# A change to a kernel

A Trainium2 kernel in raw Bass. Each change is traced through the code before it is run; then its result is given, and at the end why.

## The inputs

From the reference program:

~~~python
D_MODEL = 1024
BATCH = 1
SEQ = 512
DEPTH = 1
DEC_BATCH = 8
DEC_SEQ = 4
PAST_LEN = 1024
PAGE_SIZE = 128
HEAD_DIM = 64
N_HEADS = 8
KV_HEADS = 2
HPG = N_HEADS // KV_HEADS
ATTN_WIDTH = N_HEADS * HEAD_DIM
KV_WIDTH = KV_HEADS * HEAD_DIM
ROT_DIM = HEAD_DIM // 4
ROT_HALF = ROT_DIM // 2
ROPE_THETA = 500000.0
CMP_BLOCK = 32
CMP_STRIDE = 16
CMP_HIDDEN = 128
SEL_BLOCK = 64
TOP_N = 16
N_INIT_BLOCKS = 1
N_LOCAL_BLOCKS = 2
WINDOW = 512
QBLK = 128
GMLP_GROUPS = 4
CHUNK = 128
GMLP_GROUP_WIDTH = 128
GMLP_WIDTH = GMLP_GROUPS * GMLP_GROUP_WIDTH
N_BRANCH = 2
IN_WIDTH = ATTN_WIDTH + 6 * KV_WIDTH + 3 * N_HEADS + ATTN_WIDTH + 3 * GMLP_WIDTH + N_BRANCH * D_MODEL
NEG = -1e30
BIG = 1e30
EPS = 1e-6
kernel_name = 'nsa_gmlp_gated_hybrid_step'
~~~

The reference program's inputs, by name, type and shape:

~~~text
x_prompt: float32 [1, 512, 1024]
x_sample: float32 [8, 4, 1024]
cache_k_cmp: float32 [1, 80, 128, 2, 64]
cache_v_cmp: float32 [1, 80, 128, 2, 64]
cache_k_sel: float32 [1, 80, 128, 2, 64]
cache_v_sel: float32 [1, 80, 128, 2, 64]
cache_k_win: float32 [1, 8, 512, 2, 64]
cache_v_win: float32 [1, 8, 512, 2, 64]
page_table: int32 [8, 8]
norm_g: float32 [1, 1024]
w_in: float32 [1, 1024, 5400]
cmp_k_w1: float32 [1, 2048, 128]
cmp_k_b1: float32 [1, 128]
cmp_k_w2: float32 [1, 128, 64]
cmp_k_b2: float32 [1, 64]
cmp_v_w1: float32 [1, 2048, 128]
cmp_v_b1: float32 [1, 128]
cmp_v_w2: float32 [1, 128, 64]
cmp_v_b2: float32 [1, 64]
v_norm_g: float32 [1, 512]
v_norm_b: float32 [1, 512]
w_spatial: float32 [1, 4, 128, 128]
b_spatial: float32 [1, 4, 128]
w_pa: float32 [1, 512, 1024]
w_pb: float32 [1, 512, 1024]
w_o: float32 [1, 1024, 1024]
final_g: float32 [1024]
~~~

## The kernel

This version passes the check below. Parts that the changes do not touch are left out, as marked.

~~~python
from contextlib import ExitStack
import numpy as np
import concourse.bass as bass
from concourse import mybir
F32 = mybir.dt.float32
F32R = mybir.dt.float32r
I32 = mybir.dt.int32
U32 = mybir.dt.uint32
ALU = mybir.AluOpType
ACT = mybir.ActivationFunctionType
AX = mybir.AxisListType.X
P = 128
D = 1024
KD = D // P
TP, NB, TQ = 512, 8, 4
TS = NB * TQ
T = TP + TS
NT = TP // P
HALF = T // 2
G, J, H, DH = 2, 4, 8, 64
PAST, PAGE = 1024, 128
NCS = (PAST + TQ - 32) // 16 + 1
NCP = (TP - 32) // 16 + 1
NSEL = PAST // 64 + 1
QB = 4
NQ = NB // QB
NEG = -1e30
EPS = 1e-6
SCALE = DH ** -0.5
ROT = 16
THETA = 500000.0
C_Q, C_KCMP, C_KSEL, C_KWIN, C_GL, C_ZA, C_U, C_V, C_ZB, C_R = 0, 512, 768, 1024, 1280, 1304, 1816, 2328, 2840, 3352
SW = 280
SLOTS = [("B0", "tm", C_KCMP, 256), ("B1", "tm", C_KSEL, 256), ("C0", "tm", C_KWIN, 280),
# ... lines 35 to 42 left out
SLOT = {s[0]: n for n, s in enumerate(SLOTS)}
NRAW = 3
LAST_TILES = [4, 0, 1, 2, 3]
CONSTS = {}
def _layout(items):
    at = 0
    for name, width in items:
        CONSTS[name] = (at, at + width)
        at += width
    return at
NC_CONST = _layout([("ident", 128), ("causal", 512), ("cos_tok", 5 * ROT), ("sin_tok", 5 * ROT), ("cos_blk", NCS),
# ... lines 54 to 56 left out
def constants():
    c = np.zeros((P, NC_CONST), np.float32)
    def put(name, a):
        a = np.asarray(a, np.float32)
        c[:a.shape[0], CONSTS[name][0]:CONSTS[name][0] + a.shape[1]] = a
# ... lines 62 to 68 left out
    for i in range(5):
        pos = (i * P + p if i < NT else PAST + p % TQ).astype(np.float32)
        ang = pos[:, None] * inv[None]
        cos[:, i], sin[:, i] = np.tile(np.cos(ang), (1, 2)), np.tile(np.sin(ang), (1, 2))
# ... lines 73 to 77 left out
    put("cos_blk", np.tile(cb, (2, 1)))
    put("sin_blk", np.tile(sb, (2, 1)))
# ... lines 80 to 94 left out
    put("block_no", np.tile(np.arange(1, 15), (P, 1)))
# ... lines 96 to 99 left out
PARAMS = {}
def _params(items):
    at = 0
    for name, width in items:
        PARAMS[name] = (at, at + width)
        at += width
    return at
N_PARAM = _params([("norm_g", D), ("v_g", 512), ("v_b", 512), ("b_sp", 512), ("w2k", DH), ("w2kr", DH), ("w2v", DH),
                   ("b1k", 1), ("b1v", 1), ("b2k", 1), ("b2kr", 1), ("b2v", P)])
def plan():
    order, groups = [], []
    for s, (name, kind, _, _) in enumerate(SLOTS):
        if kind in ("tm", "wo"):
            groups += [("main", s, i, 0) for i in (range(NT + 1) if kind == "tm" else LAST_TILES)]
        elif kind == "tr":
            groups += [("main", s, a, hf) for a in range(2) for hf in range(2)]
        else:
            groups += [("main", s, a, hf, y) for a in range(2) for hf in range(2) for y in range(2)]
    state = {"n": 0}
    def main(count):
        for _ in range(count):
            if state["n"] >= len(groups):
                return
            g = groups[state["n"]]
            order.append(g)
            state["n"] += 1
            first = next(n for n, x in enumerate(groups) if x[1] == g[1])
            at = state["n"] - 1 - first
            if 1 <= g[1] < len(SLOTS) - 1 and at < 2:
                order.append(("split", g[1] + 1, at))
    order += [("norm", 0), ("split", 0, 0), ("hT", 0), ("split", 0, 1), ("norm", 1)]
    for i in range(NT + 1):
        if i < NT:
            order += [("hT", i + 1)]
        main(1)
        if i + 2 <= NT:
            order += [("norm", i + 2)]
        if i < 2:
            order += [("split", 1, i)]
    order += [("out_cmp",), ("wsT",)]
    main(5)
    order += [("rope", 0)]
    main(3)
    order += [("kT", 0)]
    main(2)
    order += [("rope", 1), ("gates",)]
    main(3)
    order += [("kT", 1), ("kTs",), ("wbd",)]
    main(3)
    order += [("gr",)]
    main(4)
    order += [("rope", 2)]
    main(3)
    order += [("qT", i) for i in range(NT)] + [("qTs",)]
    between = [(0, 1, 1, 1), (1, 1, 1, 1), (), (0, 0, 0, 1), (0, 1, 0, 1), ()]
    for c in range(6):
        for n in range(8 if c % 3 < 2 else 1):
            order += [("xt", c, n)]
            if n % 2:
                if c == 3 and n == 7:
                    order += [("sp", i) for i in range(NT + 1)] + [("load_w1v",)]
                main(between[c][n // 2])
                if c == 1:
                    order += [("ln", n // 2)]
            if c == 3 and n < 4:
                order += [("ln2", n + 1)]
            if c and n == (1 if c % 3 < 2 else 0):
                order += [("kc", c - 1)]
        if c == 2:
            order += [("ln", 4), ("lnr",), ("ln2", 0)]
        if c == 5:
            main(1)
        order += [("hid", c)]
    main(1)
    order += [("kc", 5)]
    for q in range(NQ):
        for b in range(QB * q, QB * q + QB):
            order += [("qkT", b)]
            main(1)
            order += [("qkS", b)]
        order += [("s_max", q)]
        main(1)
        order += [("s_turn", q)]
        main(1 - q)
        order += [("s_imp", q)]
        main(2 - q)
        order += [("s_exp", q)]
        main(2 - q)
        order += [("s_scale", q)]
        main(1)
        order += [("s_pv", q), ("s_out", q)]
    assert state["n"] <= 59
    units = [(i, g, y) for i in range(NT) for g in range(G) for y in range(2)]
    limit = 35 + 8 + 16 + 16 + 10
    pending = []
    def products(keep):
        while len(pending) > keep:
            order.append(pending.pop(0))
    def turn_unit(u):
        for kt in range(units[u][0] + 1):
            order.append(("pt", u, kt))
            pending.append(("pp", u, kt))
            products(2)
    order += [("cs", 0)]
    for u, (i, g, y) in enumerate(units):
        n = u % 4
        order += [("ps", u)]
        if u:
            order += [("pn", u - 1)]
        else:
            main(1)
            order += [("cn", 0)]
        main(min(1, limit - state["n"]))
        if n == 1:
            order += [("cv", i, 0), ("cv", i, 1)]
        if u:
            turn_unit(u - 1)
        if n == 0:
            order += [("ct", i, 0), ("ct", i, 1)]
        order += [("px", u)]
        if n == 0:
            products(0)
            order += [("oz", i - 1)] if i else []
        if n == 1 and i < NT - 1:
            order += [("cs", i + 1)]
        if n == 3 and i < NT - 1:
            order += [("cn", i + 1)]
    order += [("pn", len(units) - 1)]
    main(min(1, limit - state["n"]))
    turn_unit(len(units) - 1)
    products(0)
    order += [("oz", NT - 1)]
    for k in range(8):
        main(1)
        order += [("zs", k)]
    first_p = next(n for n, x in enumerate(groups) if SLOTS[x[1]][0] == "P0")
    main(first_p - state["n"])
    last = None
    while state["n"] < len(groups):
        s = groups[state["n"]]
        main(1)
        if last:
            order.append(last)
        last = None
        if len(s) == 5:
            if s[4]:
                last = ("mlo", 2 * (s[1] - SLOT["P0"]) + s[2], s[3])
            if s == ("main", SLOT["P3"], 1, 1, 1):
                order += [last, ("load_x",)]
                last = None
        elif s[1] == SLOT["WO3"]:
            last = ("fin", s[2])
    order.append(last)
    return order, units
ORDER, UNITS = plan()
MAIN = [s for s in ORDER if s[0] == "main"]
MAIN_AT = {s: n for n, s in enumerate(MAIN)}
def freed_by(s):
    if SLOTS[s[1]][1] in ("wp", "wo") or SLOTS[s[1]][0][0] == "Z":
        return "dve"
    return "act"
def t_uses(s):
    kind = s[0]
    if kind == "hT":
        return ["dve", "dve"]
    if kind in ("wsT", "wbd", "kT", "kTs", "qTs", "gr", "sp", "s_turn", "s_imp", "s_out", "cs"):
# ... lines 266 to 279 left out
T_USE, T_AT = [], {}
for _s in ORDER:
    T_AT[_s] = len(T_USE)
    T_USE += t_uses(_s)
RING = 3
LOADS = [(w, b) for w in ("kc", "vc") for b in list(range(NB)) + ["p"]] + \
        [(w, b) for b in range(NB) for w in ("ks", "kw")]
LOAD_AT = {x: n for n, x in enumerate(LOADS)}
PT_AT = {}
for _s in ORDER:
    if _s[0] in ("ct", "pt"):
        PT_AT[_s] = len(PT_AT)
NPT = 4
def part(c):
    return ("kc" if c < 3 else "vc"), c % 3
def load_freed(n):
    w, b = LOADS[n - RING]
    if w in ("ks", "kw"):
        return T_AT[("qkT", b)] + (2 if w == "ks" else 3)
    c = (0 if w == "kc" else 3) + (2 if b == "p" else b // QB)
    return T_AT[("xt", c, 0 if b == "p" else 2 * (b % QB) + 1)] + 1
def raw_count(r):
    two = lambda n: SLOTS[n // 2][0].startswith("ZA") or (SLOTS[n // 2][1] == "wp" and n % 2 == 0)
    return sum(32 if two(n) else 16 for n in range(r % NRAW, r + 1, NRAW))
def slot_used(sl):
    return max(n for n, x in enumerate(MAIN) if x[1] == sl) + 1
def hid_count(c):
    return [0, 2, 4, 5, 7, 9, 10][c]
FN_AT = {x: n for n, x in enumerate(x for x in MAIN if SLOTS[x[1]][0][0] in "UZ")}
ROPE_STEPS = [12, 24, 48]
N_OUT = 11
def nsa_gmlp_layer(nc, x_p, x_s, ck_cmp, cv_cmp, ck_sel, cv_sel, ck_win, cv_win, pages, w_in, w1k, w1v, w_sp,
                   w_pa, w_pb, w_o, final_g, params, consts, outs):
    (y_p, y_s, pk_cmp, pv_cmp, pk_sel, pv_sel, pk_win, pv_win,
     sk_cmp, sv_cmp, sk_sel, sv_sel, sk_win, sv_win, s_chunk) = outs
    ctx = ExitStack()
    with ctx:
        def sb(name, shape, dt=F32):
            return ctx.enter_context(nc.sbuf_tensor(name, shape, dt))
        def sem(name):
            return ctx.enter_context(nc.semaphore(name))
# ... lines 321 to 323 left out
        sg = sb("sg", [P, 4, T])
        za = sb("za", [P, 4, T])
        cst = sb("cst", [P, NC_CONST])
        prm = sb("prm", [P, N_PARAM])
        wsT = sb("wsT", [P, 4, P])
        w_bd = sb("w_bd", [TS, 4, TS])
# ... lines 330 to 342 left out
        penalty_sb = sb("penalty", [P, P])
        pages_sb = sb("pages_sb", [P, NB], I32)
        rows_sb = sb("rows_sb", [P, NB], U32)
        at0 = nc.sbuf_base
        arena = sb("arena", [P, 19200])
        def placed(name, col, shape, dt=F32):
            return nc.alloc_sbuf_tensor_at(name, shape, dt, offset=at0 + 4 * col)
        qT = placed("qT", 0, [P, J, TP])
        k_pad = placed("k_pad", 2048, [P, 2, G, TP])
        v_tok = placed("v_tok", 4096, [P, 2, NT + 1, P])
        U = placed("U", 5376, [P, 13824])
        x_hi, x_lo = placed("x_hi", 0, [P, 8, T], F32R), placed("x_lo", 4352, [P, 8, T], F32R)
        def cs(name, rows=P):
            return cst[0:rows, CONSTS[name][0]:CONSTS[name][1]]
        def pm(name, rows=P):
            return prm[0:rows, PARAMS[name][0]:PARAMS[name][1]]
        ident = cs("ident")
        penalty = penalty_sb[:, :]
        x_in = U[:, 0:5120].rearrange("p (i c) -> p i c", i=5)
        junk = U[:, 5120:6144]
        kq = U[:, 0:5120].rearrange("p (i c) -> p i c", i=5)
        vg = U[:, 5120:7680].rearrange("p (i c) -> p i c", i=5)
        ws_raw = U[:, 7680:8192].rearrange("p (g s) -> p g s", g=4)
        ring = U[:, 8192:11264].rearrange("p (r c) -> p r c", r=RING)
        w1_at = [U[:, 11264:13312].rearrange("p (j n) -> p j n", j=16), U[:, 4096:6144].rearrange("p (j n) -> p j n", j=16)]
        xt = U[:, 0:4096].rearrange("p (q g m) -> p q g m", q=4, g=G)
        xtp = U[:, 0:512].rearrange("p (q g m) -> p q g m", q=4, g=G)
        hid = U[:, 13312:13312 + 504].rearrange("p (g n) -> p g n", g=G)
        t1, t2 = U[:, 7680:7680 + 252], U[:, 7936:7936 + 252]
        rt = U[:, 13312:13824]
        vs = U[:, 0:4096].rearrange("p (b s d) -> p b s d", b=QB, s=8)
        vw = U[:, 4096:6144].rearrange("p (b s d) -> p b s d", b=QB, s=4)
        kt_s = U[:, 6144:7168]
        kt_w = U[:, 7168:7680]
        ptr = [U[:, 7680:8192], U[:, 12928:13440]]
        pts = U[:, 13440:13824]
        ps = U[:, 11264:12928]
        SEL, WIN, CMP = 0, 1056, 1600
        pb = U[:, 0:4096].rearrange("p (b j k) -> p b j k", b=2, j=J)
        ptb = U[:, 4096:6144].rearrange("p (r n) -> p r n", r=NPT)
        cp = U[:, 6144:6144 + J * G * NCP]
        sig = U[:, 5120:13824].rearrange("p (n t) -> p n t", t=T)
        def sig_at(b, d):
            n = 3 + 8 * b + d
            return sig[:, n if n < 16 else n - 16, :]
        xr = U[:, 0:5120].rearrange("p (i c) -> p i c", i=5)
        bank = [ctx.enter_context(nc.psum_tensor(n, [P, 512], F32)) for n in ("m0", "m1", "t0", "t1", "s0", "s1", "s2", "o")]
        M, TB, S, O = bank[0:2], bank[2:4], bank[4:7], bank[7]
        x_loaded = [sem(f"x_loaded{n}") for n in range(NT + 1)]
        norm_g_loaded, ident_loaded, const_loaded, small_loaded = (sem("norm_g_loaded"), sem("ident_loaded"),
                                                                   sem("const_loaded"), sem("small_loaded"))
        raw_loaded = [sem(f"raw_loaded{n}") for n in range(NRAW)]
        w1_loaded = [sem("w1k_loaded"), sem("w1v_loaded")]
        ring_loaded = [sem(f"ring_loaded{n}") for n in range(RING)]
        v_loaded = sem("v_loaded")
        xr_loaded = [sem(f"xr_loaded{n}") for n in range(NT + 1)]
        x_split, x_lo_done, fg_loaded = sem("x_split"), sem("x_lo_done"), sem("fg_loaded")
        out_done, cmp_out = sem("out_done"), sem("cmp_out")
        win_out, y_out = sem("win_out"), sem("y_out")
        rows_ready, ws_masked, rope_step = sem("rows_ready"), sem("ws_masked"), sem("rope_step")
# ... lines 403 to 408 left out
        t_done, t_act, t_dve = sem("t_done"), sem("t_act"), sem("t_dve")
        gl_tanh, gate_ready = sem("gl_tanh"), sem("gate_ready")
        var_ready, std_ready, vn_ready = sem("var_ready"), sem("std_ready"), sem("vn_ready")
        wsT_ready, kT_ready, new_ready, qbd_ready = sem("wsT_ready"), sem("kT_ready"), sem("new_ready"), sem("qbd_ready")
        wbd_ready = sem("wbd_ready")
# ... lines 414 to 426 left out
        def count(which, upto, engine):
            return sum(1 for e in which[:upto] if e == engine)
        main_by = [freed_by(s) for s in MAIN]
        def wait_main_bank(eng, n):
            if n >= 2:
                e = main_by[n - 2]
                eng.wait_ge(main_act if e == "act" else main_dve, count(main_by, n - 1, e))
        def wait_t_bank(eng, t):
            if t >= 2:
                e = T_USE[t - 2]
                eng.wait_ge(t_act if e == "act" else t_dve, count(T_USE, t - 1, e))
        def wait_evacuated(eng, t):
            e = T_USE[t]
            eng.wait_ge(t_act if e == "act" else t_dve, count(T_USE, t + 1, e))
        def wait_main_read(eng, s):
            n = MAIN_AT[s]
            e = main_by[n]
            eng.wait_ge(main_act if e == "act" else main_dve, count(main_by, n + 1, e))
        def wait_tmp_read(eng, k):
            s = list(FN_AT)[k]
            if SLOTS[s[1]][0].startswith("ZA"):
                wait_main_read(eng, s)
            else:
                eng.wait_ge(mix_fn, k + 1 - (8 if k >= 16 else 0))
        def tok(i):
            return slice(i * P, (i + 1) * P) if i < NT else slice(TP, T)
        def n_sp(i):
            return P if i < NT else TS
        def split_parts(sl, hf, r, w):
            ks = slice(4 * hf, 4 * hf + 4)
            hi, lo, x = w_hi[:, sl % 2, ks, 0:w], w_lo[:, sl % 2, ks, 0:w], raw[:, r, :, 0:w]
            if not SLOTS[sl][0].startswith("ZA"):
                return [(hi, lo, x)]
            xs = x.rearrange("p k (g j d) -> p k g j d", g=G, j=2)
            return [(*(a[:, :, j * P:(j + 1) * P].rearrange("p k (g d) -> p k g d", g=G) for a in (hi, lo)), xs[:, :, :, j, :])
                    for j in range(2)]
        def xt_parts(c, n, tb):
            if c % 3 == 2:
                return [(xtp[64 * r:64 * r + 64, :, g, :], tb[64 * g:64 * g + 64, 256 * r:256 * r + 256].rearrange("p (q m) -> p q m", q=4))
                        for r in range(2) for g in range(G)]
            b, r = divmod(n, 2)
            return [(xt[64 * r:64 * r + 64, :, g, b * P:(b + 1) * P], tb[64 * g:64 * g + 64, :].rearrange("p (q m) -> p q m", q=4))
                    for g in range(G)]
        def last_of(name):
            return ("main", SLOT[name], NT, 0)
# ... lines 472 to 475 left out
        def _(sp):
            def load_raw(r):
                s, hf = divmod(r, 2)
                if s >= len(SLOTS):
                    return
                name, kind, c0, w = SLOTS[s]
                if r >= NRAW:
                    sp.wait_ge(lo_done, r - NRAW + 1)
                dst = raw[:, r % NRAW, :, 0:w]
                ks = slice(4 * hf, 4 * hf + 4)
                if name.startswith("ZA"):
                    n = int(name[2])
                    for g in range(G):
                        a = c0 + g * 256 + n * 128
                        sp.dma_start(raw[:, r % NRAW, :, g * 128:g * 128 + 128],
                                     w_dram[:, ks, a:a + 128]).then_inc(raw_loaded[r % NRAW], 16)
                elif kind == "wp" and hf == 0:
                    for g in range(G):
                        sp.dma_start(raw[64 * g:64 * g + 64, r % NRAW, :, 0:w],
                                     w_pa.rearrange("(g k d) n -> g d k n", g=G, k=J)[g, :, :, c0:c0 + w]).then_inc(raw_loaded[r % NRAW], 16)
                elif kind == "wp":
                    sp.dma_start(dst, w_pb.rearrange("(k p) n -> p k n", p=P)[:, :, c0:c0 + w]).then_inc(raw_loaded[r % NRAW], 16)
                elif kind == "wo":
                    sp.dma_start(dst, wo_dram[:, ks, c0:c0 + w]).then_inc(raw_loaded[r % NRAW], 16)
                else:
                    sp.dma_start(dst, w_dram[:, ks, c0:c0 + w]).then_inc(raw_loaded[r % NRAW], 16)
            def load_x(i):
                sp.dma_start(x_in[0:n_sp(i), i, :], x_p[tok(i), :] if i < NT else x_s).then_inc(x_loaded[i], 16)
            load_x(0)
            sp.dma_start(pm("norm_g"), params[:, 0:D]).then_inc(norm_g_loaded, 16)
            sp.dma_start(ident, consts[:, 0:P]).then_inc(ident_loaded, 16)
            load_raw(0)
            load_raw(1)
            load_x(1)
            load_x(2)
            load_raw(2)
            load_x(3)
            load_x(4)
            sp.dma_start(prm[:, D:N_PARAM], params[:, D:N_PARAM]).then_inc(const_loaded, 16)
            sp.dma_start(cst[:, P:NC_CONST], consts[:, P:NC_CONST]).then_inc(const_loaded, 16)
            sp.dma_start(pages_sb[:, :], pages).then_inc(small_loaded, 16)
            sp.dma_start(ws_raw, w_sp).then_inc(small_loaded, 16)
            sp.dma_start(w1_at[0], w1k.rearrange("(j p) n -> p j n", p=P)).then_inc(w1_loaded[0], 16)
            n_win = 0
            for s in ORDER:
                if s[0] == "split":
                    load_raw(2 * s[1] + s[2] + NRAW)
                elif s == ("load_w1v",):
                    sp.wait_ge(vn_ready, NT + 1)
                    sp.wait_ge(t_done, T_AT[("sp", NT)] + 1)
                    sp.wait_ge(out_done, 16 * N_OUT)
                    sp.dma_start(w1_at[1], w1v.rearrange("(j p) n -> p j n", p=P)).then_inc(w1_loaded[1], 16)
                elif s[0] == "xt" and s[2] == 0 and s[1] % 3 < 2:
                    for b in range(2 * n_win, 2 * n_win + 2):
                        sp.dma_start(sk_win[b, 0:512 - TQ, :], ck_win[b, TQ:512, :]).then_inc(win_out, 16)
                        sp.dma_start(sv_win[b, 0:512 - TQ, :], cv_win[b, TQ:512, :]).then_inc(win_out, 16)
                    n_win += 1
                elif s[0] == "oz" and s[1] == NT - 1:
                    sp.wait_ge(pt_used, len(PT_AT))
                    sp.dma_start(xr[96:128, NT, :], x_s).then_inc(xr_loaded[NT], 16)
                    sp.dma_start(pm("norm_g"), final_g).then_inc(fg_loaded, 16)
                elif s[0] == "load_x":
                    sp.wait_ge(main_done, MAIN_AT[("main", SLOT["P3"], 1, 1, 1)] + 1)
                    for i in range(NT):
                        sp.dma_start(xr[:, i, :], x_p[tok(i), :]).then_inc(xr_loaded[i], 16)
                elif s[0] == "fin":
                    i = s[1]
                    for n in range(2):
                        sp.wait_ge(f_out, 2 * LAST_TILES.index(i) + n + 1)
# ... lines 545 to 550 left out
            sp.wait_ge(win_out, 16 * 2 * NB)
            sp.wait_ge(out_done, 16 * N_OUT)
            sp.wait_ge(cmp_out, 32)
        @block.gpsimd
        def _(pool):
# ... lines 556 to 558 left out
            pool.memset(st[:, 64:80], 0.0).then_inc(pads_zero, 1)
            pool.wait_ge(small_loaded, 32)
            pool.affine_select(out=ws_raw, in_=ws_raw, compare_op=ALU.is_ge, fill=0.0, base=0,
                               pattern=[[0, 4], [-1, P]], channel_multiplier=1).then_inc(ws_masked, 1)
            steps = [0]
            def rope(x, cos, sin, a, b):
                pool.tensor_tensor(a, x, cos, ALU.mult).then_inc(rope_step, 1)
                pool.tensor_tensor(b, x, sin, ALU.mult).then_inc(rope_step, 1)
                steps[0] += 2
                pool.wait_ge(rope_step, steps[0])
                nd = len(a.shape)
                lo, hi = (slice(None),) * (nd - 1) + (slice(0, 8),), (slice(None),) * (nd - 1) + (slice(8, 16),)
                pool.tensor_tensor(x[lo], a[lo], b[hi], ALU.subtract).then_inc(rope_step, 1)
                pool.tensor_tensor(x[hi], a[hi], b[lo], ALU.add).then_inc(rope_step, 1)
                steps[0] += 2
                pool.wait_ge(rope_step, steps[0])
            def rope_all(c0, heads):
                cos = cs("cos_tok").rearrange("p (i r) -> p i r", i=5)
                sin = cs("sin_tok").rearrange("p (i r) -> p i r", i=5)
                for rows, i0, i1 in [(P, 0, 2), (P, 2, 4), (TS, NT, NT + 1)]:
                    n = i1 - i0
                    for h0 in range(0, heads, 4):
                        hn = min(4, heads - h0)
                        a, b = (rt[0:rows, o:o + n * hn * ROT].rearrange("p (i h r) -> p i h r", i=n, h=hn) for o in (0, 256))
                        x = kq[0:rows, i0:i1, c0 + h0 * DH:c0 + (h0 + hn) * DH].rearrange("p i (h d) -> p i h d", h=hn)[:, :, :, 0:ROT]
                        shape = [rows, n, hn, ROT]
                        rope(x, cos[0:rows, i0:i1, :].unsqueeze(2).broadcast_to(shape),
                             sin[0:rows, i0:i1, :].unsqueeze(2).broadcast_to(shape), a, b)
            def store(dst_p, dst_s, src_p, src_s, done):
                pool.dma_start(dst_p.rearrange("(i p) c -> p i c", p=P), src_p).then_inc(done, 16)
                pool.dma_start(dst_s, src_s).then_inc(out_done, 16)
            def load(n):
                w, b = LOADS[n]
# ... lines 592 to 605 left out
            def load_upto(n):
                while loaded[0] < min(n, len(LOADS)):
                    load(loaded[0])
                    loaded[0] += 1
            new_rows = lambda d: d[:, 512 - TQ:512, :]
            for s in ORDER:
# ... lines 612 to 631 left out
                elif s == ("ln2", NT):
                    pool.wait_ge(vn_ready, NT + 1)
                    pool.dma_start(s_chunk, vg[0:TS, NT, :]).then_inc(out_done, 16)
                elif s[0] == "xt" and s[2] % 2 == 0:
                    w, c = part(s[1])
# ... lines 637 to 651 left out
        def _(act):
            for s in ORDER:
# ... lines 654 to 745 left out
                elif kind == "xt" and T_USE[t] == "act":
# ... lines 747 to 750 left out
                    if n == 1 and c == 0:
                        act.wait_ge(out_done, 16 * (N_OUT - 1))
                        act.wait_ge(cmp_out, 32)
                    for dst, src in xt_parts(c, n, TB[t % 2]):
# ... lines 755 to 770 left out
                elif kind == "qkT":
                    b = s[1]
                    for k, dst in ((0, kt_s[:, 0:512]), (2, kt_w)):
# ... lines 774 to 776 left out
                        else:
                            act.wait_ge(out_done, 16 * N_OUT)
                        nc.scalar.copy(dst, TB[(t + k) % 2][:, :]).then_inc(t_act, 1)
                elif kind == "s_max":
# ... lines 781 to 819 left out
                elif kind == "zs":
                    k = s[1]
                    if k == 0:
                        act.wait_ge(pt_used, len(PT_AT))
                        act.wait_ge(mix_ready, NT)
                    if k == 4:
                        act.wait_ge(mix_fn, 16)
                    nc.scalar.copy(x_hi[:, k, :], (za if k < 4 else sg)[:, k % 4, :]).then_inc(x_split, 1)
                elif kind == "main" and s[4]:
                    dt, hf = 2 * (s[1] - SLOT["P0"]) + s[2], s[3]
                    act.wait_ge(m_sum, 2 * dt + hf + 1)
# ... lines 831 to 838 left out
        def _(dve):
            v = nc.vector
            steps = [0]
            def seq(ins):
                steps[0] += 1
                ins.then_inc(dve_step, 1)
                dve.wait_ge(dve_step, steps[0])
            def inverse_root(root, x, a):
                seq(v.reciprocal(root, root))
                seq(v.tensor_tensor(a, root, root, ALU.mult))
                seq(v.tensor_tensor(a, a, x, ALU.mult))
                seq(v.tensor_scalar(a, a, -0.5, 1.5, ALU.mult, ALU.add))
                seq(v.tensor_tensor(root, root, a, ALU.mult))
            for s in ORDER:
                kind = s[0]
                t = T_AT[s]
                if kind == "norm":
                    i = s[1]
                    r = n_sp(i)
                    if i == 0:
                        v.memset(st[:, 0:30], 1.0).then_inc(st_ready, 1)
                        dve.wait_ge(norm_g_loaded, 16)
                    dve.wait_ge(ssq_ready, i + 1)
                    v.tensor_scalar(st[0:r, 5 + i:6 + i], st[0:r, i:i + 1], 1.0 / D, EPS, ALU.mult, ALU.add).then_inc(root_in, 1)
                    dve.wait_ge(root_done, i + 1)
                    inverse_root(st[0:r, 10 + i:11 + i], st[0:r, 5 + i:6 + i], st[0:r, 120:121])
                    v.scalar_tensor_tensor(x_in[0:r, i, :], x_in[0:r, i, :], st[0:r, 10 + i:11 + i], pm("norm_g", r),
                                           ALU.mult, ALU.mult).then_inc(h_ready, 1)
                elif kind == "out_cmp":
                    dve.wait_ge(small_loaded, 32)
                    dve.wait_ge(const_loaded, 32)
                    v.tensor_scalar(rows_sb[:, :], pages_sb[:, :], 16.0, cs("group_mod"), ALU.mult, ALU.add).then_inc(rows_ready, 1)
                elif kind == "split":
                    _, sl, hf = s
                    r, w = 2 * sl + hf, SLOTS[sl][3]
                    dve.wait_ge(hi_done, r + 1)
                    for hi, lo, x in split_parts(sl, hf, r % NRAW, w):
                        ins = v.tensor_tensor(lo, x, hi.bitcast(F32), ALU.subtract)
                    ins.then_inc(lo_done, 1)
                elif kind == "hT":
                    i = s[1]
                    n = n_sp(i)
                    for hf in range(2):
                        dve.wait_ge(hT_hi, 2 * i + hf + 1)
                        v.tensor_tensor(h_lo[:, 4 * hf:4 * hf + 4, tok(i)],
                                        TB[(t + hf) % 2][:, 0:4 * n].rearrange("p (k n) -> p k n", k=4),
                                        h_hi[:, 4 * hf:4 * hf + 4, tok(i)].bitcast(F32), ALU.subtract).then_inc(t_dve, 1)
                elif kind == "wsT":
                    dve.wait_ge(t_done, t + 1)
                    v.tensor_copy(wsT[:, :, :], TB[t % 2][:, :].rearrange("p (g n) -> p g n", g=4)).then_inc(t_dve, 1)
                elif kind == "wbd":
# ... lines 890 to 917 left out
                elif kind == "gr":
# ... lines 919 to 923 left out
                    v.tensor_reduce(gate_row[:, :, :], tmp[:, 0, 0:48].rearrange("p (q r h) -> p q r h", q=NQ, r=3), AX, ALU.add)\
                        .then_inc(t_dve, 1)
                elif kind == "ln":
                    i = s[1]
                    r = n_sp(i)
# ... lines 929 to 932 left out
                    v.tensor_scalar(st[0:r, 20 + i:21 + i], st[0:r, 107:108], EPS, None, ALU.add).then_inc(var_ready, 1)
                elif kind == "ln2":
                    i = s[1]
                    if i == 0:
# ... lines 937 to 940 left out
                    seq(v.scalar_tensor_tensor(x, x, st[0:r, 15 + i:16 + i], pm("v_g", r), ALU.subtract, ALU.mult))
                    v.scalar_tensor_tensor(x, x, st[0:r, 25 + i:26 + i], pm("v_b", r), ALU.mult, ALU.add).then_inc(vn_ready, 1)
                elif kind == "sp":
                    i = s[1]
# ... lines 945 to 954 left out
                elif kind == "main" and SLOTS[s[1]][0][0] in "UZ":
# ... lines 956 to 959 left out
                    if name[0] == "U":
                        wait_main_read(dve, s)
                        x = sg[:, 2 * int(name[1]) + a, c]
                        if k == 0:
                            wait_evacuated(dve, T_AT[("sp", NT)])
                        v.tensor_tensor(x, x, f, ALU.mult).then_inc(mix_fn, 1)
                    else:
                        dve.wait_ge(act_fn, k - 8 + 1)
                        tile = 2 * int(name[2]) + a
                        if name[1] == "A":
                            v.scalar_tensor_tensor(za[:, tile, c], f, 1.0, M[n % 2][:, 0:HALF], ALU.add, ALU.mult).then_inc(main_dve, 1)
                        else:
                            v.scalar_tensor_tensor(f, f, 1.0, M[n % 2][:, 0:HALF], ALU.add, ALU.mult).then_inc(main_dve, 1)
                            wait_main_read(dve, s)
                            v.scalar_tensor_tensor(sg[:, tile, c], sg[:, tile, c], 0.5, f, ALU.mult, ALU.mult).then_inc(mix_fn, 1)
                elif kind == "xt" and T_USE[t] == "dve":
                    c, n = s[1], s[2]
                    dve.wait_ge(t_done, t + 1)
                    if n == 0 and c:
                        dve.wait_ge(hid_sum, hid_count(c))
                    if c == 0 and n == 0:
                        dve.wait_ge(out_done, 16 * (N_OUT - 1))
                        dve.wait_ge(cmp_out, 32)
                    for dst, src in xt_parts(c, n, TB[t % 2]):
                        ins = v.tensor_copy(dst, src)
                    ins.then_inc(t_dve, 1)
                elif kind == "kc":
                    c = s[1]
                    dve.wait_ge(kc_done, c + 1)
                    if c < 3:
                        nb, nn = (QB, NCS) if c < 2 else (1, NCP)
                        for out, at, b2, tab in ((t1, 0, "b2k", "cos_blk"), (t2, 256, "b2kr", "sin_blk")):
                            seq(v.scalar_tensor_tensor(out[:, 0:nb * nn].rearrange("p (b n) -> p b n", b=nb),
                                                       S[2][:, at:at + nb * nn].rearrange("p (b n) -> p b n", b=nb), pm(b2),
                                                       cs(tab)[:, 0:nn].unsqueeze(1).broadcast_to([P, nb, nn]), ALU.add, ALU.mult))
                        if c < 2:
# ... lines 996 to 1022 left out
                    q = s[1]
                    dve.wait_ge(t_done, t + 1)
                    pj = pj_sum[0:NCS, 0:32]
                    v.tensor_reduce(pj.rearrange("p (b t) -> p b t", b=8),
                                    TB[t % 2][0:NCS, 0:P].rearrange("p (b j t) -> p b t j", b=8, j=J), AX, ALU.add).then_inc(t_dve, 1)
                    wait_evacuated(dve, t)
                    v.tensor_copy(pj_sum[0:NCS, 32:160].rearrange("p (b j t) -> p b j t", b=8, j=J),
                                  pj.rearrange("p (b t) -> p b t", b=8).unsqueeze(2).broadcast_to([NCS, 8, J, TQ])).then_inc(s_pj, 1)
                elif kind == "s_imp":
                    q = s[1]
                    dve.wait_ge(t_done, t + 1)
                    im = TB[t % 2][:, 1:15]
                    seq(v.tensor_reduce(st[:, 34:35], im, AX, ALU.min))
                    v.scalar_tensor_tensor(pick[:, 0:14], im, st[:, 34:35], cs("block_no"), ALU.is_le, ALU.mult).then_inc(t_dve, 1)
                    wait_evacuated(dve, t)
                    seq(v.tensor_reduce(st[:, 35:36], pick[:, 0:14], AX, ALU.max))
                    seq(v.tensor_scalar(st[:, 65:79], cs("block_no"), st[:, 35:36], NEG, ALU.is_equal, ALU.mult))
                    seq(v.tensor_copy(penalty.rearrange("p (n r) -> p n r", r=8), st[:, 64:80].unsqueeze(2).broadcast_to([P, 16, 8])))
                    nm = cs("new_mask")[:, q * TS:(q + 1) * TS]
                    for k in range(2):
                        v.tensor_tensor_reduce(ps[:, 512 * k:512 * k + 512].rearrange("p (s m) -> p s m", s=4),
                                               S[k][:, :].rearrange("p (s m) -> p s m", s=4),
                                               penalty.unsqueeze(1).broadcast_to([P, 4, P]), 1.0, -3e38, ALU.add, ALU.max,
                                               st[:, 40 + k:41 + k])
                    v.tensor_tensor_reduce(ps[:, 1024:1056], O[:, 64:96], nm, 1.0, -3e38, ALU.add, ALU.max, st[:, 42:43])
                    v.tensor_tensor_reduce(ps[:, WIN + 512:WIN + 544], O[:, 96:128], nm, 1.0, -3e38, ALU.add, ALU.max, st[:, 43:44])
                    early = S[2][:, 0:512:P]
                    seq(v.tensor_tensor(early, early, cs("win_mask"), ALU.add))
                    seq(v.tensor_reduce(st[:, 44:45], S[2][:, :], AX, ALU.max))
                    seq(v.tensor_reduce(st[:, 38:39], st[:, 40:43], AX, ALU.max))
                    seq(v.tensor_reduce(st[:, 39:40], st[:, 43:45], AX, ALU.max))
                    v.tensor_scalar(st[:, 46:48], st[:, 38:40], -SCALE, None, ALU.mult).then_inc(s_bias2, 1)
                elif kind == "s_scale":
                    q = s[1]
                    dve.wait_ge(s_exp, q + 1)
                    seq(v.tensor_tensor(st[:, 49:50], st[:, 49:50], st[:, 50:51], ALU.add))
                    seq(v.reciprocal(st[:, 36:38], st[:, 48:50]))
# ... lines 1060 to 1073 left out
                elif kind == "s_out":
# ... lines 1075 to 1078 left out
                    for g in range(G):
                        for j in range(J):
                            r = slice(64 * g, 64 * g + 64)
                            z = za[r, j, TP + 16 * q:TP + 16 * q + 16].rearrange("p (b t) -> p b t", b=QB)
                            o = TB[t % 2][r, 0:P].rearrange("p (b h t) -> p b h t", b=QB, h=H)[:, :, g * J + j, :]
                            ins = v.scalar_tensor_tensor(z, o, 0.5, z, ALU.mult, ALU.mult)
                    ins.then_inc(t_dve, 1)
                elif kind == "cs":
# ... lines 1087 to 1090 left out
                    else:
                        dve.wait_ge(t_done, T_AT[("ct", i - 1, 1)] + 1)
                    c3 = cp.rearrange("p (h n) -> p h n", h=H)
                    cm = cs("cmp_mask")[:, i * NCP:(i + 1) * NCP].unsqueeze(1).broadcast_to([P, H, NCP])
# ... lines 1095 to 1117 left out
                elif kind == "ps":
# ... lines 1119 to 1124 left out
                    else:
                        dve.wait_ge(t_done, T_AT[("pt", u - 2, UNITS[u - 2][0])] + 1)
                    for j in range(J):
                        k = J * u + j
# ... lines 1129 to 1182 left out
                elif kind == "fin":
                    i = s[1]
                    k = LAST_TILES.index(i)
                    r = slice(0, P) if i < NT else slice(96, 128)
                    dve.wait_ge(f_ssq, 3 * len(LAST_TILES) + k + 1)
                    seq(v.tensor_reduce(st[r, i:i + 1], st[r, 20 + 4 * i:24 + 4 * i], AX, ALU.add))
                    v.tensor_scalar(st[r, 5 + i:6 + i], st[r, i:i + 1], 1.0 / D, EPS, ALU.mult, ALU.add).then_inc(f_ms, 1)
# ... lines 1190 to 1198 left out
        def _(pe):
            mm = nc.tensor.matmul
            def passes(out, lhs, rhs, n, before=None):
                for k in range(n):
                    if before:
                        before(k)
                    for a, b in ((0, 0), (0, 1), (1, 0)):
                        ins = mm(out, lhs(a, k), rhs(b, k), start=(k == 0 and a + b == 0), stop=(k == n - 1 and a == 1))
                return ins
            for s in ORDER:
# ... lines 1209 to 1231 left out
                elif kind == "wbd":
                    wait_evacuated(pe, T_AT[("wsT",)])
                    pe.wait_ge(const_loaded, 32)
                    mm(tb[0:TS, 0:16].rearrange("p (g t) -> p g t", g=4), cs("repeat4", TQ), wsT[0:TQ, :, 0:TQ], start=True, stop=True)\
                        .then_inc(t_done, 1)
# ... lines 1237 to 1258 left out
                elif kind == "main":
# ... lines 1260 to 1266 left out
                    if mk in ("tm", "wo"):
                        i = s[2]
                        if sl == 0:
                            wait_evacuated(pe, T_AT[("hT", i)] + 1)
                        before = (lambda k: pe.wait_ge(m_lo, 2 * k + 2)) if s == ("main", SLOT["WO0"], LAST_TILES[0], 0) else None
                        c = tok(i) if i < NT else slice(T - P, T)
# ... lines 1273 to 1285 left out
                elif kind == "sp":
                    i = s[1]
                    n = n_sp(i)
                    pe.wait_ge(vn_ready, i + 1)
                    if i == NT:
                        wait_evacuated(pe, T_AT[("wbd",)])
                    for g in range(4):
                        w = wsT[:, g, :] if i < NT else w_bd[:, g, :]
# ... lines 1294 to 1310 left out
                elif kind == "hid":
                    c = s[1]
                    w, cc = part(c)
                    w1 = w1_at[c // 3]
                    pe.wait_ge(w1_loaded[c // 3], 16)
                    for k in range(8 if cc < 2 else 1):
                        if k >= (6 if cc < 2 else 0):
                            wait_evacuated(pe, T_AT[("xt", c, k)])
                    if c:
                        pe.wait_ge(hid_ready, hid_count(c))
# ... lines 1321 to 1363 left out
                elif kind == "qkS":
                    b = s[1]
                    for k in range(3):
                        wait_evacuated(pe, T_AT[("qkT", b)] + k)
                    if b == 0:
                        pe.wait_ge(kc_ready, 6)
                        wait_evacuated(pe, T_AT[("qTs",)])
                        wait_evacuated(pe, T_AT[("kTs",)])
                    if b == QB:
                        pe.wait_ge(s_exp, 1)
# ... lines 1374 to 1395 left out
                    def turn(k):
                        c0 = (0, 0, 512, WIN)[k]
                        wait_t_bank(pe, t + k)
                        for m in range(4):
                            ins = pe.transpose(TB[(t + k) % 2][:, m * P:(m + 1) * P], ps[:, c0 + m * P:c0 + (m + 1) * P], ident)
                        ins.then_inc(t_done, 1)
# ... lines 1402 to 1423 left out
                elif kind == "cs":
                    i = s[1]
                    if i == 0:
                        wait_evacuated(pe, T_AT[("qT", NT - 1)])
                        wait_evacuated(pe, T_AT[("kT", 1)])
                    for j in range(J):
                        ins = mm(tb[:, j * 2 * NCP:(j + 1) * 2 * NCP].rearrange("p (g n) -> p g n", g=G), qT[:, j, tok(i)], kcp[:, :, :], start=True, stop=True)
# ... lines 1431 to 1438 left out
                elif kind == "cv":
                    i, g = s[1], s[2]
                    if g == 0 and i:
                        pe.wait_ge(mix_ready, i)
                    wait_evacuated(pe, T_AT[("ct", i, g)])
                    mm(O[64 * g:64 * g + 64, :], vcp[:, g * DH:(g + 1) * DH], ptb[0:NCP, PT_AT[("ct", i, g)] % NPT, :], start=True, stop=False,
                       skip_group_check=True).then_inc(pt_used, 1)
# ... lines 1446 to 1464 left out
                elif kind == "pp":
                    u, k = s[1], s[2]
                    i, g, y = UNITS[u]
                    wait_evacuated(pe, T_AT[("pt", u, k)])
                    mm(O[64 * g:64 * g + 64, :], v_tok[:, y, k, g * DH:(g + 1) * DH], ptb[:, PT_AT[("pt", u, k)] % NPT, :],
                       start=False, stop=(y == 1 and k == i), skip_group_check=True).then_inc(pt_used, 1)
OUTS = [("y_p", (TP, D)), ("y_s", (TS, D)), ("pk_cmp", (TP, P)), ("pv_cmp", (TP, P)), ("pk_sel", (TP, P)),
        ("pv_sel", (TP, P)), ("pk_win", (TP, P)), ("pv_win", (TP, P)), ("sk_cmp", (TS, P)), ("sv_cmp", (TS, P)),
        ("sk_sel", (TS, P)), ("sv_sel", (TS, P)), ("sk_win", (NB, 512, P)), ("sv_win", (NB, 512, P)), ("s_chunk", (TS, 512))]
def kernel(x_prompt, x_sample, cache_k_cmp, cache_v_cmp, cache_k_sel, cache_v_sel, cache_k_win, cache_v_win, page_table,
# ... lines 1475 to 1478 left out
    A = np.asarray
    def rows(a, n=P):
        return np.ascontiguousarray(np.broadcast_to(A(a).reshape(1, -1), (n, A(a).size)))
    def turned(a):
        return np.concatenate([a[..., 8:16], a[..., 0:8], a[..., 16:]], -1)
    def column(a):
        return np.tile(A(a).reshape(-1, 1), (P // A(a).size, 1))
    params = np.zeros((P, N_PARAM), np.float32)
# ... lines 1487 to 1503 left out
    for name, a in given:
        a = np.ascontiguousarray(a)
        arrays["in_" + name] = a
        args.append(nc.dram_tensor("in_" + name, a.shape, mybir.dt.from_np(a.dtype), kind="ExternalInput").ap())
    outs = [nc.dram_tensor("out_" + name, shape, F32, kind="ExternalOutput").ap() for name, shape in OUTS]
# ... lines 1509 to 1518 left out
~~~

## The check

Each version is built for the chip and then run in the instruction-level simulator with its race detector on. The run must end, and the outputs must be finite and agree with the reference within bounds. A version can fail by a data race, a semaphore race, a deadlock, NaN or inf, wrong values, a read of memory that it has not written, or a refusal by the build. The simulator fills memory that was never written with NaN and refuses most reads of bytes that still belong to an earlier tile. The race detector takes semaphore waits and drains, with what follows from them, as order. Queue order serves between TensorE's matmuls and transposes, except in the row-tile case below; on another engine it does not order a compute instruction's write after an earlier compute instruction's read, whatever the distance. It also counts as data races, when nothing orders them, two engines on one PSUM bank and 32-partition quadrant, reads included; two matmuls from different row tiles of one tiling mode into one bank and quadrant; and two Pool instructions in which different Q7 cores both read or both write the same 16 partitions, the cores being counted from each operand's start partition. A wait on an engine's compute instruction covers its earlier compute instructions. Most reads of SBUF or PSUM bytes last written under another tensor's name are refused, padding included.

## Change 1, to the kernel above

~~~diff
--- before.py
+++ after.py
@@ -125,17 +125,20 @@
             state["n"] += 1
             first = next(n for n, x in enumerate(groups) if x[1] == g[1])
             at = state["n"] - 1 - first
-            if 1 <= g[1] < len(SLOTS) - 1 and at < 2:
-                order.append(("split", g[1] + 1, at))
-    order += [("norm", 0), ("split", 0, 0), ("hT", 0), ("split", 0, 1), ("norm", 1)]
+            if 1 <= g[1] < len(SLOTS) - 1:
+                step = 2 if len(g) == 5 else 1
+                if at in (step, 2 * step):
+                    order.append(("low", g[1] + 1, at // step - 1))
+                if at in (0, step):
+                    order.append(("split", g[1] + 1, at // step))
+    order += [("norm", 0), ("split", 0, 0), ("hT", 0), ("low", 0, 0), ("split", 0, 1), ("low", 0, 1), ("norm", 1)]
     for i in range(NT + 1):
         if i < NT:
             order += [("hT", i + 1)]
         main(1)
         if i + 2 <= NT:
             order += [("norm", i + 2)]
-        if i < 2:
-            order += [("split", 1, i)]
+        order += {0: [("load_params",)], 1: [("split", 1, 0)], 2: [("low", 1, 0), ("split", 1, 1)], 3: [("low", 1, 1)]}.get(i, [])
     order += [("out_cmp",), ("wsT",)]
     main(5)
     order += [("rope", 0)]
@@ -151,22 +154,22 @@
     order += [("rope", 2)]
     main(3)
     order += [("qT", i) for i in range(NT)] + [("qTs",)]
-    between = [(0, 1, 1, 1), (1, 1, 1, 1), (), (0, 0, 0, 1), (0, 1, 0, 1), ()]
+    between = [(0, 1, 1, 1), (1, 1, 1, 1), (), (0, 0, 0, 0), (0, 1, 1, 1), ()]
     for c in range(6):
         for n in range(8 if c % 3 < 2 else 1):
             order += [("xt", c, n)]
             if n % 2:
-                if c == 3 and n == 7:
-                    order += [("sp", i) for i in range(NT + 1)] + [("load_w1v",)]
+                if c == 4 and n == 3:
+                    order += [("sp", i) for i in range(NT + 1)]
                 main(between[c][n // 2])
                 if c == 1:
                     order += [("ln", n // 2)]
-            if c == 3 and n < 4:
-                order += [("ln2", n + 1)]
             if c and n == (1 if c % 3 < 2 else 0):
                 order += [("kc", c - 1)]
         if c == 2:
-            order += [("ln", 4), ("lnr",), ("ln2", 0)]
+            order += [("ln", 4), ("lnr",)]
+        if c == 3:
+            order += [("ln2", i) for i in range(NT + 1)]
         if c == 5:
             main(1)
         order += [("hid", c)]
@@ -182,13 +185,15 @@
         order += [("s_turn", q)]
         main(1 - q)
         order += [("s_imp", q)]
+        main(1)
+        order += [("s_mask", q)]
         main(2 - q)
         order += [("s_exp", q)]
-        main(2 - q)
+        main(1)
         order += [("s_scale", q)]
         main(1)
         order += [("s_pv", q), ("s_out", q)]
-    assert state["n"] <= 59
+    assert 59 <= state["n"] <= 61
     units = [(i, g, y) for i in range(NT) for g in range(G) for y in range(2)]
     limit = 35 + 8 + 16 + 16 + 10
     pending = []
@@ -209,7 +214,7 @@
         else:
             main(1)
             order += [("cn", 0)]
-        main(min(1, limit - state["n"]))
+        main(min(2 if u in (1, 2, 3, 4, 5, 8) else 1, limit - state["n"]))
         if n == 1:
             order += [("cv", i, 0), ("cv", i, 1)]
         if u:
@@ -225,7 +230,7 @@
         if n == 3 and i < NT - 1:
             order += [("cn", i + 1)]
     order += [("pn", len(units) - 1)]
-    main(min(1, limit - state["n"]))
+    main(min(2, limit - state["n"]))
     turn_unit(len(units) - 1)
     products(0)
     order += [("oz", NT - 1)]
@@ -364,7 +369,7 @@
         vg = U[:, 5120:7680].rearrange("p (i c) -> p i c", i=5)
         ws_raw = U[:, 7680:8192].rearrange("p (g s) -> p g s", g=4)
         ring = U[:, 8192:11264].rearrange("p (r c) -> p r c", r=RING)
-        w1_at = [U[:, 11264:13312].rearrange("p (j n) -> p j n", j=16), U[:, 4096:6144].rearrange("p (j n) -> p j n", j=16)]
+        w1_at = [U[:, 11264:13312].rearrange("p (j n) -> p j n", j=16), za[:, :, :].rearrange("p j t -> p (j t)")[:, 0:2048].rearrange("p (j n) -> p j n", j=16)]
         xt = U[:, 0:4096].rearrange("p (q g m) -> p q g m", q=4, g=G)
         xtp = U[:, 0:512].rearrange("p (q g m) -> p q g m", q=4, g=G)
         hid = U[:, 13312:13312 + 504].rearrange("p (g n) -> p g n", g=G)
@@ -511,19 +516,16 @@
             load_raw(2)
             load_x(3)
             load_x(4)
-            sp.dma_start(prm[:, D:N_PARAM], params[:, D:N_PARAM]).then_inc(const_loaded, 16)
-            sp.dma_start(cst[:, P:NC_CONST], consts[:, P:NC_CONST]).then_inc(const_loaded, 16)
-            sp.dma_start(pages_sb[:, :], pages).then_inc(small_loaded, 16)
-            sp.dma_start(ws_raw, w_sp).then_inc(small_loaded, 16)
-            sp.dma_start(w1_at[0], w1k.rearrange("(j p) n -> p j n", p=P)).then_inc(w1_loaded[0], 16)
             n_win = 0
             for s in ORDER:
-                if s[0] == "split":
+                if s[0] == "low":
                     load_raw(2 * s[1] + s[2] + NRAW)
-                elif s == ("load_w1v",):
-                    sp.wait_ge(vn_ready, NT + 1)
-                    sp.wait_ge(t_done, T_AT[("sp", NT)] + 1)
-                    sp.wait_ge(out_done, 16 * N_OUT)
+                elif s[0] == "load_params":
+                    sp.dma_start(prm[:, D:N_PARAM], params[:, D:N_PARAM]).then_inc(const_loaded, 16)
+                    sp.dma_start(cst[:, P:NC_CONST], consts[:, P:NC_CONST]).then_inc(const_loaded, 16)
+                    sp.dma_start(pages_sb[:, :], pages).then_inc(small_loaded, 16)
+                    sp.dma_start(ws_raw, w_sp).then_inc(small_loaded, 16)
+                    sp.dma_start(w1_at[0], w1k.rearrange("(j p) n -> p j n", p=P)).then_inc(w1_loaded[0], 16)
                     sp.dma_start(w1_at[1], w1v.rearrange("(j p) n -> p j n", p=P)).then_inc(w1_loaded[1], 16)
                 elif s[0] == "xt" and s[2] == 0 and s[1] % 3 < 2:
                     for b in range(2 * n_win, 2 * n_win + 2):
@@ -868,7 +870,7 @@
                     dve.wait_ge(small_loaded, 32)
                     dve.wait_ge(const_loaded, 32)
                     v.tensor_scalar(rows_sb[:, :], pages_sb[:, :], 16.0, cs("group_mod"), ALU.mult, ALU.add).then_inc(rows_ready, 1)
-                elif kind == "split":
+                elif kind == "low":
                     _, sl, hf = s
                     r, w = 2 * sl + hf, SLOTS[sl][3]
                     dve.wait_ge(hi_done, r + 1)
@@ -1038,6 +1040,8 @@
                     seq(v.tensor_reduce(st[:, 35:36], pick[:, 0:14], AX, ALU.max))
                     seq(v.tensor_scalar(st[:, 65:79], cs("block_no"), st[:, 35:36], NEG, ALU.is_equal, ALU.mult))
                     seq(v.tensor_copy(penalty.rearrange("p (n r) -> p n r", r=8), st[:, 64:80].unsqueeze(2).broadcast_to([P, 16, 8])))
+                elif kind == "s_mask":
+                    q = s[1]
                     nm = cs("new_mask")[:, q * TS:(q + 1) * TS]
                     for k in range(2):
                         v.tensor_tensor_reduce(ps[:, 512 * k:512 * k + 512].rearrange("p (s m) -> p s m", s=4),
~~~

### Trace

**Step 1. Hunks, in order.**
- `main` in `plan()`: `split` (hi, act) and a new `low` (lo, DVE) become separate entries, `step` apart. Buffers `raw`, `w_hi`, `w_lo`; semaphores `hi_done`, `lo_done`.
- Prologue: `low` entries and `load_params` enter the order.
- `between`, `sp`, `ln2`: moved later; `load_w1v` is removed.
- Sampling loop: `s_mask` is added and the counts change; the assertion becomes 59 to 61.
- Unit loop: two mains at u in (1,2,3,4,5,8), and two after the last `pn`.
- `w1_at[1]`: moves from `U[:, 4096:6144]` to `za`.
- SP: parameter loads move to `load_params`, raw loads go with `low`, and the three waits before w1v go.
- DVE: `split` becomes `low`; `s_mask` is cut out of `s_imp`.

Lines are left out in SLOTS, `t_uses`, the act, DVE and PE bodies; their text is not assumed.

**Step 2. Does the hi/lo split lose an order?** First trips: `split 0,0`, `hT 0`, `low 0,0`, `split 0,1`, `low 0,1`. `low` keeps `dve.wait_ge(hi_done, r + 1)`. SP at `low 0,0` calls `load_raw(3)`, which waits `lo_done` >= 1, exactly that entry. A middle `tm` slot has split half 0 at at=0, low 0 and split 1 at at=1, low 1 at at=2, all inside five groups. `wp` has step 2: at 0, 2, 4 of eight. Slot 1 is scheduled explicitly after i = 1, 2, 3, before its first main. Closed by `lo_done, r - NRAW + 1`.

**Step 3. Can `load_params` starve an early waiter?** SP reaches it after waiting `lo_done` 1 and 2. Those need act, DVE, PE transposes and `ident_loaded`, loaded earlier. Pool waits `small_loaded` 32, but its printed `pads_zero` memset precedes that wait, and DVE first waits for both semaphores at `out_cmp`, later in ORDER. No cycle in the printed lines.

**Step 4. w1v in `za`: who else touches those bytes?** `za` has 4*544 = 2176 columns, and w1v takes 2048 under the same tensor name. The load precedes any printed write of `za`. PE waits `w1_loaded[1]` before hid 3. Mains: 5, then 5+3+2+3+3+4+3 = 28; c0 adds 3 and c1 adds 4, giving 35; c4 adds 3, c5 adds 1: 39 at hid 5. The terms 35+8+16 in `limit` and `FN_AT` put seven `tm` slots (35 groups), U (8), then Z (16). ZA starts at 43, after hid 5 on PE. DVE's ZA write waits `act_fn`, which follows that later main; a wait on a PE instruction covers its earlier ones. Closed, as far as the left-out act lines allow.

**Step 5. The removed waits: does the old region still get protected?** `vw` takes 4096:6144 over `kq[4]` and `vg`. The stores from `kq` are awaited by `out_done, 16 * (N_OUT - 1)` at xt 0. The last compute readers of `vg` are PE `sp`, now at c=4, n=3, before hid 5. `s_chunk` reads 7168:7680, under `kt_w`, and act waits `16 * N_OUT` there. The pool waits before `vw` are left out.

**Step 6. `ln2`, `sp`, U.** `ln2` 0..4 follow xt 3,7; `sp` follows in c4, n=3, just before the first U main (index 35). DVE's `wait_evacuated(dve, T_AT[("sp", NT)])` points backwards in the order. Closed.

**Step 7. `s_mask`.** Its S and O reads follow the `t_done` wait of `s_imp` on the same engine, and `penalty` is closed with `seq`. Intervening mains use M banks. Closed.

**Step 8. The assertion.** After hid 5, main(1) gives 40. q=0: 4+1+1+1+2+1+1 = 11, giving 51, so ZA (43..50) is complete before `s_out`. q=1: 4+1+0+1+1+1+1 = 9, giving 60, inside 59..61. Index 59 is the first R group, issued before `s_pv 1`; its tile n=3 half is U columns 6752:7024, in `kt_s`, whose last reader `qkS` 7 precedes that main on PE. Any special wait of the first R group is left out.

**Step 9. The unit loop's total.** u=0: main(1), then 1: 62. u=1..5: ten, 72. u=6, 7: 74. u=8: 76. u=9..15: seven, 83. After the last `pn`: min(2, 85-83) = 2, giving 85. The old version arrived at 59+1+16+1 = 77 here.

**Step 10. What does the unchanged `zs` loop then issue?** `for k in range(8): main(1)` moves 85 to 93; the old one moved 77 to 85. Where does P0 begin? R is 2*1024 columns wide, that is 16 tiles in `sig_at`, two halves each: 32 groups. 59+32 = 91, agreeing with 16+10 = 26 groups for tiles 3..15 in `limit`. So `first_p` is 91. The old run had `main(6)` left; now `main(first_p - state["n"])` is `main(-2)`, an empty range. P0 groups 91 and 92 have gone out inside the `zs` loop, at k=6 and k=7.

**Step 11. Consequence in ORDER.** Group 91 is ("main", P0, 0, 0, 0), group 92 ("main", P0, 0, 0, 1). Only the final while loop sets `last = ("mlo", ...)` for `s[4]` groups, and it starts at group 93. So ("mlo", 0, 0) is never appended: 15 entries, where 4 slots * 2 * 2 = 16 belong. WO0 does `pe.wait_ge(m_lo, 2 * k + 2)`, up to 16 at k=7, two per k: one for each half. With 15 producers the wait for 16 cannot be met, taking one increment per `mlo`, as that formula indicates (the body is left out).

**Step 12. Is there an earlier stop?** At k=7 the order is main 92, then `zs 7`. Act handles main 92 through `kind == "main" and s[4]`: `act.wait_ge(m_sum, 2 * dt + hf + 1)`, here 1. That sum needs PE's y=1 product, over `w_pb` and the sg half, `x_hi[:, 4..7]`. `x_hi[:, 7]` is written by `zs 7`, which stands behind that wait on act. The Trainium skill's PSUM page states that ScalarE's queue is strict FIFO, so `zs 7` cannot pass. If PE waits for the complete split, act waits for DVE, DVE for PE, and PE for act: a cycle. The PE wait lines are left out; without that wait PE would read unwritten `x_hi`, but the passing kernel had to order this read across engines.

**Step 13. Weighing.** The raw ring, the `za` alias and `s_mask` close in the printed lines. The overrun by two P0 groups is arithmetic, independent of timing. It first closes a wait cycle at `zs 7`, and even past that the missing `mlo` leaves PE short at WO0. The forecast is a hang.

Verdict before the run: it deadlocks (chance of passing: 4 in 100).

### Result

The version deadlocked.

~~~text
DeadlockException: Deadlock detected!
simulate(): machine quiescent with 43 timeline(s) still parked — deadlock:
  core 0 I-1221: parked on SemWait { wait: SyncWait { sync_type: semaphore, id: 187, ant_name: Some("m_sum"), wait_mode: sem_ge_imm, wait_value: Some(1), wait_reg: None }, receive_overhead_ns: 8 }
  core 0 I-189: parked on SemWait { wait: SyncWait { sync_type: semaphore, id: 143, ant_name: Some("lo_done"), wait_mode: sem_ge_imm, wait_value: Some(45), wait_reg: None }, receive_overhead_ns: 0 }
  core 0 I-2447: parked on SemWait { wait: SyncWait { sync_type: semaphore, id: 146, ant_name: Some("main_done"), wait_mode: sem_ge_imm, wait_value: Some(93), wait_reg: None }, receive_overhead_ns: 7 }
[cut]
~~~

## Trying a fix

Steps 10 to 12 found it. `m_sum` at 1 is the wait of group 92 that step 12 gives act; `main_done` at 93 is that group's completion, likely DVE's wait. `lo_done` at 45 is SP's `load_raw(47)`, waiting behind them. The `zs` loop must stop at `first_p`.

~~~diff
--- before.py
+++ after.py
@@ -235,8 +235,8 @@
     products(0)
     order += [("oz", NT - 1)]
+    first_p = next(n for n, x in enumerate(groups) if SLOTS[x[1]][0] == "P0")
     for k in range(8):
-        main(1)
+        main(min(1, first_p - state["n"]))
         order += [("zs", k)]
-    first_p = next(n for n, x in enumerate(groups) if SLOTS[x[1]][0] == "P0")
     main(first_p - state["n"])
     last = None
~~~

The loop now issues groups 85 to 90 and none at k=6 and 7, so all 16 `mlo` entries exist and every `zs` precedes P0. New risk: groups 85 to 90 write `sig` tiles 0 to 2 over `ptb` and `cp`, the first before act's `pt_used` wait. PE's earlier `pp` and `ct` reads precede those mains, so `main_done` should order them. Left-out waits, and faults hidden behind the hang, remain the main doubt. Chance of passing: 77 in 100.

The patched version passed the check.

The pass confirms that, with six groups in the `zs` loop, the new order runs to its end and checks out; it was not run on a chip. It cures the fault and keeps the rest of the change, giving up only the early issue of groups 91 and 92, which stood just before the `zs` entries at k=6 and 7. `main(first_p - state["n"])` now issues nothing. Reading `main_done` as likely DVE's, and the ordering through PE, rested on left-out lines; the pass shows no race there.

## Why change 1 failed

An in-order engine must meet the entry that produces data before the entry that waits for a result made from it; the Trainium skill's PSUM page calls ScalarE's queue strict FIFO. Before the change the `zs` loop ended at 85 and `main(6)` followed, so P0 came after every `zs`. The cyclic wait is made of the code's semaphores, with PE's wait for the split inferred from left-out lines, so a chip should hang too (not run).

The trace in hindsight. The forecast was right. Step 10 decided it, and step 12 followed group 92 to the wait ahead of `zs 7`; the message bears out both the awaited value and the index. Step 12 guessed the PE wait, which stays unprinted; steps 4, 5 and 8 rested partly on left-out lines. Step 11 named a second fault, 15 `mlo` entries where 16 are needed; the run stopped before it, and the patched version does not have it, since the while loop starts at group 91. The patched version's pass settles for the checker the doubts on `za`, the removed waits and `s_mask`.

To carry over. When a change issues more groups early from one shared counter, recount the counter through every later fixed-count loop up to the next boundary; a `main(first_p - state["n"])` with a negative argument hides an overrun that can place a consumer ahead of its producer on one engine.
